# A change to a kernel

A Trainium2 kernel in raw Bass. Each change is traced through the code before it is run; then its result is given, and at the end why.

## The inputs

From the reference program:

~~~python
D_MODEL = 1024
BATCH = 1
SEQ = 2048
DEPTH = 1
DEC_BATCH = 1
DEC_SEQ = 32
PAST_LEN = 4096
CHUNK = 64
HEAD_DIM = 64
N_HEADS = 8
N_KV_HEADS = 2
GROUP = N_HEADS // N_KV_HEADS
ATTN_WIDTH = N_HEADS * HEAD_DIM
KV_WIDTH = N_KV_HEADS * HEAD_DIM
CONV_WIDTH = D_MODEL // 2
MIX_WIDTH = ATTN_WIDTH + CONV_WIDTH
IN_COLS = ATTN_WIDTH + 2 * KV_WIDTH + 2 * CONV_WIDTH
WINDOW = 128
WINDOW_CHUNKS = WINDOW // CHUNK
ROT_DIM = HEAD_DIM // 4
ROPE_THETA = 500000.0
ATTN_SCALE = HEAD_DIM ** -0.5
CONV_K = 31
FFN_CONV_K = 3
D_FF = 2816
PLE_DIM = 256
LN_EPS = 1e-5
DEEPNORM_ALPHA = (2.0 * DEPTH) ** 0.25
DEEPNORM_BETA = (8.0 * DEPTH) ** -0.25
kernel_name = 'hybrid_streaming_conformer_swa_step'
_drawn_inputs = setup_inputs
def setup_inputs(seed: int = 0) -> dict:
    key = jax.random.key(seed)
    ks = jax.random.split(key, 26)
    def nrm(k, shape, scale):
        return jax.random.normal(k, shape, jnp.float32) * scale
    return {
        'x_prompt': nrm(ks[0], (BATCH, SEQ, D_MODEL), 1.0),
        'x_sample': nrm(ks[1], (DEC_BATCH, DEC_SEQ, D_MODEL), 1.0),
        'p_prompt': nrm(ks[2], (DEPTH, BATCH, SEQ, PLE_DIM), 1.0),
        'p_sample': nrm(ks[3], (DEPTH, DEC_BATCH, DEC_SEQ, PLE_DIM), 1.0),
        'cache_attn_k': nrm(ks[4], (DEPTH, DEC_BATCH, WINDOW, N_KV_HEADS, HEAD_DIM), 1.0),
        'cache_attn_v': nrm(ks[5], (DEPTH, DEC_BATCH, WINDOW, N_KV_HEADS, HEAD_DIM), 1.0),
        'state_conv': nrm(ks[6], (DEPTH, DEC_BATCH, CONV_K - 1, CONV_WIDTH), 0.5),
        'state_ffn_conv': nrm(ks[7], (DEPTH, DEC_BATCH, FFN_CONV_K - 1, 2 * D_FF), 1.0),
        'w_in': nrm(ks[8], (DEPTH, D_MODEL, IN_COLS), D_MODEL ** -0.5),
        'attn_sinks': nrm(ks[9], (DEPTH, N_HEADS), 0.5),
        'conv_dw_w': nrm(ks[10], (DEPTH, CONV_K, CONV_WIDTH), CONV_K ** -0.5),
        'conv_dw_b': nrm(ks[11], (DEPTH, CONV_WIDTH), 0.02),
        'conv_ln_g': 1.0 + nrm(ks[12], (DEPTH, CONV_WIDTH), 0.02),
        'conv_ln_b': nrm(ks[13], (DEPTH, CONV_WIDTH), 0.02),
        'w_out': nrm(ks[14], (DEPTH, MIX_WIDTH, D_MODEL), MIX_WIDTH ** -0.5 * DEEPNORM_BETA),
        'ln1_g': 1.0 + nrm(ks[15], (DEPTH, D_MODEL), 0.02),
        'ln1_b': nrm(ks[16], (DEPTH, D_MODEL), 0.02),
        'w_up': nrm(ks[17], (DEPTH, D_MODEL, 2 * D_FF), D_MODEL ** -0.5),
        'ffn_dw_w': nrm(ks[18], (DEPTH, FFN_CONV_K, 2 * D_FF), FFN_CONV_K ** -0.5),
        'ffn_dw_b': nrm(ks[19], (DEPTH, 2 * D_FF), 0.02),
        'w_down': nrm(ks[20], (DEPTH, D_FF, D_MODEL), D_FF ** -0.5 * DEEPNORM_BETA),
        'ln2_g': 1.0 + nrm(ks[21], (DEPTH, D_MODEL), 0.02),
        'ln2_b': nrm(ks[22], (DEPTH, D_MODEL), 0.02),
        'w_pe': nrm(ks[23], (DEPTH, PLE_DIM, D_MODEL), PLE_DIM ** -0.5 * DEEPNORM_BETA),
        'w_pg': nrm(ks[24], (DEPTH, D_MODEL, D_MODEL), D_MODEL ** -0.5),
        'b_pg': nrm(ks[25], (DEPTH, D_MODEL), 0.02),
    }
def setup_inputs(seed=0):
    import zlib
    import numpy as np
    out = dict(_drawn_inputs(seed))
    spreads = {}
    factors = {'attn_sinks': 32.859,
     'conv_dw_b': 6.604,
     'conv_ln_g': 21.598,
     'conv_ln_b': 21.584,
     'ln1_g': 2.805,
     'ln1_b': 2.827,
     'ffn_dw_b': 7.32,
     'ln2_g': 7.561,
     'ln2_b': 7.76,
     'b_pg': 64.0}
    for name, (base, spread) in spreads.items():
        noise = np.random.default_rng([zlib.crc32(name.encode()), seed]).standard_normal(out[name].shape)
        drawn = base * np.exp(spread * noise) if base else spread * noise
        out[name] = jnp.asarray(drawn.astype(out[name].dtype))
    for name, factor in factors.items():
        out[name] = (out[name] * factor).astype(out[name].dtype)
    return out
~~~

## The kernel

This version passes the check below. Parts that the changes do not touch are left out, as marked.

~~~python
import numpy as np
import concourse.bass as bass
from concourse import mybir
F32 = mybir.dt.float32
F32R = mybir.dt.float32r
ALU = mybir.AluOpType
ACT = mybir.ActivationFunctionType
AX = mybir.AxisListType
P = 128
D_MODEL, SEQ, DEC, PAST = 1024, 2048, 32, 4096
CHUNK, HD, N_HEADS, N_KV, WINDOW = 64, 64, 8, 2, 128
ROT, THETA = HD // 4, 500000.0
ATTN_W, KV_W, CONV_W = N_HEADS * HD, N_KV * HD, D_MODEL // 2
CONV_K, FFN_K, D_FF, PLE = 31, 3, 2816, 256
EPS, ALPHA, SCALE = 1e-5, 2.0 ** 0.25, HD ** -0.5
TOKENS = SEQ + DEC
KB = D_MODEL // P
HB = ATTN_W // P
FB = D_FF // P
# ... lines 20 to 26 stand in the diff
GAP = LENS[LAST]
SMP = GAP + FHALO
WIDTH = LENS[:LAST] + [SMP + DEC]
WM = max(WIDTH)
# ... lines 31 to 42 stand in the diff
    PARAMS[_n] = _at
    _at += _w
PARAM_COLS = _at
GLU = list(range(2 * HB))
KVQ = list(range(2 * HB, 2 * HB + 2 + HB))
IN_K, IN_V, IN_Q = 2 * HB, 2 * HB + 1, 2 * HB + 2
LATE = [IN_K] + list(range(IN_Q, IN_Q + HB))
N_IN = IN_Q + HB
PARTS = [list(range(0, 8)), list(range(8, 16)), list(range(16, FB))]
PANEL = {"in": 0, "out": N_IN, "pg": N_IN + KB, "u": N_IN + 2 * KB, "d": N_IN + 2 * KB + 2 * FB,
# ... lines 53 to 59 stand in the diff
def plan():
    out = []
    def stage(*what):
        out.append(what)
    def mix_at(t, k):
        if k == 0:
            stage("vt", t)
        for u in range(UNITS[t]):
            for n, name in enumerate(("scores", "divide", "turn", "mixed")):
                if k == 1 + 4 * u + n:
                    stage(name, t, u)
        if k == 5 + 4 * (UNITS[t] - 1) + 1:
# ... lines 72 to 78 left out
            stage("taps", t, *taps[k])
        if k in (7, 12, 20):
            stage("conv_in", t, {7: 1, 12: 2, 20: 3}[k])
        for name, n in (("tree", 25), ("mean", 26), ("centre", 26), ("square", 27), ("sqtree", 28), ("var", 29),
# ... lines 83 to 89 stand in the diff
            c, k = left[0]
            if k == 31:
                stage("conv_in", 0, c)
            m = min(n, k)
            stage("taps", 0, c, m)
            left[0][1] -= m
# ... lines 96 to 119 stand in the diff
    stage("conv_add", 0, 3)
    stage("tree", "cln", 0)
    stage("out_half", 0)
    stage("first_mean", HB - 1, HB)
    stage("out_half", 1)
# ... lines 125 to 131 stand in the diff
            stage("out", i, m)
            if ("ln1", i) in RUNNING and m:
                stage("run", i, m)
        stage("tree", "ln1", i)
        fill = [("d", i - 1, 2, m) for m in range(KB)] if i else [("in", 1, g) for g in LATE]
        if 1 <= i < LAST:
            stage("x_load", i + 1)
            fill += [("in", i + 1, g) for g in GLU + KVQ]
        if 1 <= i < LAST:
# ... lines 141 to 144 left out
            if i == LAST - 1:
# ... lines 146 to 179 left out
        for k, two_groups in enumerate(slots):
# ... lines 181 to 198 left out
            if i < LAST:
                mix_at(i + 1, k)
            else:
                for name, *some in late.get(k, ()):
                    stage(name, "ln2", i - 1, *some)
    for m in range(KB):
        stage("d", LAST, 2, m)
# ... lines 206 to 208 left out
    stage("tree", "ln2", LAST)
    stage("last_norm")
    return out
PLAN = plan()
ORDER = [e for e in PLAN if e[0] in MAIN]
# ... lines 214 to 220 stand in the diff
PIECES = [slice(k, k + 2) for k in range(0, KB, 2)]
# ... lines 222 to 228 stand in the diff
    return sum(HB if e == ("cln", 0) else len(pieces(*e)) for e in list(LN_NO)[:n])
def ready_before(t):
    return sum(len(pieces("ln1", i)) for i in range(t))
def pieces(name, t):
    return PIECES if (name, t) in RUNNING + SPREAD else [slice(0, HB if name == "cln" else KB)]
# ... lines 234 to 238 left out
def f_slot(t, j):
    return (t * (FB + PB) + j) % FS
def unit_no(t, u):
    return sum(UNITS[:t]) + u
class Chain:
    def __init__(self, eng, sem):
        self.eng, self.sem, self.n = eng, sem, 0
    def step(self, ins):
        ins.then_inc(self.sem, 1)
        self.n += 1
    def wait(self):
        self.eng.wait_ge(self.sem, self.n)
def build(nc, I, O):
    sem = nc.alloc_semaphore
    at = [-(-nc.sbuf_base // 32) * 32]
    def place(name, cols, dt=F32, offset=None):
        size = int(np.prod(cols)) * 4
        if offset is None:
            offset = at[0]
            at[0] += -(-size // 32) * 32
        return nc.alloc_sbuf_tensor_at(name, [P, *cols], dt, offset=offset)
    HW = FHALO + WM
# ... lines 261 to 263 left out
    h_raw = place("h_raw", [KB, HW], F32, offset=h_base)
    a_hi = place("a_hi", [KB, WM], F32R)
    a_lo, a_raw = [], []
    for half in range(2):
        a_base = at[0]
        a_lo.append(place(f"a_lo{half}", [HB, WM], F32R))
        a_raw.append(place(f"a_raw{half}", [HB, WM], F32, offset=a_base))
    res = place("res", [KB, WM])
# ... lines 272 to 278 stand in the diff
    f_base = at[0]
    f_lo = place("f_lo", [FS, WM], F32R)
    x1_raw = place("x1_raw", [KB, WM], F32, offset=f_base)
    g_in = place("g_in", [HB, G_COLS])
    gate = place("gate", [2, WM])
    acc = place("acc", [2, WM])
    u_base = at[0]
# ... lines 286 to 299 stand in the diff
    ident = place("ident", [P])
    mean8 = place("mean8", [P])
    mean4 = place("mean4", [P])
    h_keep = place("h_keep", [KB, FHALO])
# ... lines 304 to 317 stand in the diff
        return par[:, PARAMS[name] + k:PARAMS[name] + k + 1]
    pe_main = sem("pe_main")
    raw_in = [sem(f"raw_in{k}") for k in range(RS)]
    w_hi_done, w_lo_done = sem("w_hi_done"), sem("w_lo_done")
    first_hi, first_lo = sem("first_hi"), sem("first_lo")
    const_in, const_set, zero_set, state_in, cache_in = (
# ... lines 324 to 330 stand in the diff
    conv_in, conv_read, conv_done, halo_done = sem("conv_in"), sem("conv_read"), sem("conv_done"), sem("halo_done")
    z_done, down_done, sig_done, ple_done, ple_added = (
        sem(n) for n in ("z_done", "down_done", "sig_done", "ple_done", "ple_added"))
    tap0_done, taps_done, silu_done, prod_done, f_hi_done, f_lo_done, kept_done = (
        sem(n) for n in ("tap0_done", "taps_done", "silu_done", "prod_done", "f_hi_done", "f_lo_done", "kept_done"))
    sum_done, mean_done, centred, sq_done, sqsum_done, var_done, std_done, scaled, affine_done = (
        sem(n) for n in ("sum_done", "mean_done", "centred", "sq_done", "sqsum_done", "var_done", "std_done", "scaled",
                         "affine_done"))
    hi_done, h_halo, h_ready, mix_lo, att_hi, att_lo = (
        sem(n) for n in ("hi_done", "h_halo", "h_ready", "mix_lo", "att_hi", "att_lo"))
    vt_done, vtok_done, mask_set, s_done, neg_max, exp_done, prob_done, turn_done, probt_done, o_done, att_done = (
        sem(n) for n in ("vt_done", "vtok_done", "mask_set", "s_done", "neg_max", "exp_done", "prob_done", "turn_done",
                         "probt_done", "o_done", "att_done"))
    end_act, end_dve = sem("end_act"), sem("end_dve")
    dve_step, act_step = sem("dve_step"), sem("act_step")
    y_out, rows_out, cache_out = sem("y_out"), sem("rows_out"), sem("cache_out")
# ... lines 347 to 353 left out
    def taken(eng, e):
# ... lines 355 to 359 left out
        elif kind == "in":
            eng.wait_ge(qk_done, t * (1 + HB) + (k - IN_V if k >= IN_Q else 0) + 1)
# ... lines 362 to 373 left out
            eng.wait_ge(ple_added, t * KB + k + 1)
    def prompt_and_sample(t, prompt_at, sample_at):
        return [(0, prompt_at, LENS[t])] + ([(SMP, sample_at, DEC)] if t == LAST else [])
    def windows(t):
# ... lines 378 to 384 stand in the diff
            return a_raw[1][:, :, 0:w], a_hi[:, HB:KB, 0:w], a_lo[1][:, :, 0:w], HB, w
        if name == "ln1":
            c = slice(FHALO, FHALO + w)
            return h_raw[:, :, c], h_hi[:, :, c], h_lo[:, :, c], KB, w
        return res[:, :, 0:w], None, None, KB, w
    with nc.Block() as block:
        @block.sync
        def _(sp):
            def load_behind(n):
# ... lines 394 to 404 stand in the diff
                        sp.dma_start(x1_raw[:, b, 0:WIDTH[1]],
                                     I["xT"].rearrange("(b p) t -> p b t", p=P)[:, b, STARTS[1]:STARTS[1] + WIDTH[1]]
                                     ).then_inc(x1_in, 16)
                if n == N_IN:
                    for m in range(XS):
                        sp.dma_start(xres[:, m, 0:WIDTH[0]], I["xT"][m * P:m * P + P, 0:WIDTH[0]]).then_inc(xres_in[m], 16)
                if n == 2 * N_IN:
                    sp.dma_start(O["ks"][:, 0:WINDOW - DEC], I["kc"][:, DEC:]).then_inc(cache_out, 16)
                    sp.dma_start(O["vs"][:, 0:WINDOW - DEC], I["vc"][:, DEC:]).then_inc(cache_out, 16)
            for n, e in enumerate(ORDER):
                if n >= RS:
                    sp.wait_ge(w_lo_done, n - RS + 1)
                if n == 1:
                    sp.wait_ge(x_in[0], 16)
                w = blocks_in(e) * P
                sp.dma_start(w_raw[:, n % RS, 0:w], I["panels"][panel_of(e), :, 0:w]).then_inc(raw_in[n % RS], 16)
                load_behind(n)
            last = LAST % 2
            sp.wait_ge(qk_done, NT * (1 + HB))
            sp.wait_ge(v_done, NT)
            sp.dma_start(O["kp"], k_ext[:, last, K_CACHE - WINDOW:K_CACHE]).then_inc(rows_out, 16)
            sp.dma_start(O["vp"], v_ext[:, last, K_CACHE - WINDOW:K_CACHE]).then_inc(rows_out, 16)
            sp.dma_start(O["ks"][:, WINDOW - DEC:], k_ext[:, last, K_SMP:K_SMP + DEC]).then_inc(rows_out, 16)
            sp.dma_start(O["vs"][:, WINDOW - DEC:], v_ext[:, last, K_SMP:K_SMP + DEC]).then_inc(rows_out, 16)
            sp.wait_ge(glu_done, NT * HB)
            sp.wait_ge(state_in, 16)
            sp.dma_start(O["glast"][:, 0], g_in[:, :, G_STATE - HALO:G_STATE]).then_inc(rows_out, 16)
            sp.dma_start(O["glast"][:, 1], g_in[:, :, G_END - HALO:G_END]).then_inc(rows_out, 16)
            sp.wait_ge(kept_done, 2 * FB)
            sp.dma_start(O["ulast"], u_last[:]).then_inc(rows_out, 16)
            y = O["yT"].rearrange("(b p) t -> p b t", p=P)
            for half in range(2):
                b = slice(HB * half, HB * half + HB)
                sp.wait_ge(end_act, LAST_ACT if half else HB)
                if half:
                    sp.wait_ge(end_dve, KB - LAST_ACT)
                for tok, c, cnt in prompt_and_sample(LAST, STARTS[LAST], SEQ):
                    sp.dma_start(y[:, b, c:c + cnt], res[:, b, tok:tok + cnt]).then_inc(y_out, 16)
            sp.wait_ge(rows_out, 7 * 16)
            sp.wait_ge(cache_out, 2 * 16)
            sp.wait_ge(y_out, 16 * (NT + 3))
        @block.gpsimd
        def _(pool):
# ... lines 448 to 455 left out
            for n, e in enumerate(ORDER):
                w = blocks_in(e) * P
                pool.wait_ge(w_hi_done if n else first_hi, n + 1)
                for half, c in enumerate((slice(0, w // 2), slice(w // 2, w))):
                    if n == 0 and half:
                        pool.wait_ge(w_hi_done, 1)
                    ins = pool.tensor_tensor(w_lo[:, n % WS, c], w_raw[:, n % RS, c], w_hi[:, n % WS, c].bitcast(F32),
# ... lines 463 to 467 left out
        def _(pe):
# ... lines 469 to 494 left out
            def out_half(m):
# ... lines 496 to 509 left out
            def group(e):
# ... lines 511 to 518 left out
                for k in range(done, len(xs)):
# ... lines 520 to 526 left out
                    mm = multiply(n, k, xs[k], out, k == 0, k == len(xs) - 1)
                mm.then_inc(pe_main, 1)
            def values_by_token(t):
# ... lines 530 to 538 left out
                for n, (c, keys) in enumerate(windows(t)):
                    mm = pe.transpose(ps[0:keys, AUX + n // 4, n % 4 * P:n % 4 * P + P], v_ext[:, t % 2, c:c + keys], ident[:])
                mm.then_inc(vt_done, 1)
            def scores(t, u):
                rows, keys, smp = unit(t, u)
                first = t == 0 and u == 0
                if u == 0:
                    pe.wait_ge(qk_done, (t + 1) * (1 + HB))
                    pe.wait_ge(vtok_done, t + 1)
                    if first:
                        pe.wait_ge(mask_set, 1)
                else:
                    pe.wait_ge(att_done, unit_no(t, u))
                for h in range(HB):
# ... lines 553 to 566 stand in the diff
                rows, keys, smp = unit(t, u)
                pe.wait_ge(prob_done, unit_no(t, u) + 1)
                for h in range(N_HEADS):
                    mm = pe.transpose(ps[0:keys, AUX + h // HB, h % HB * P:h % HB * P + rows], prob[0:rows, h, 0:keys],
                                      ident[0:rows, 0:rows])
# ... lines 572 to 583 stand in the diff
            def mean(name, t, done, arrived, b):
                ones = mean4 if name == "cln" else mean8
                if (name, t) in DIRECT:
                    sum_of_blocks(name, t, done, b, ones)
# ... lines 588 to 590 left out
            def sum_of_blocks(name, t, done, b, ones):
# ... lines 592 to 600 left out
                for k in range(nb):
                    if k == nb - 1 and name == "ln1" and done is mean_done:
                        pe.wait_ge(z_done, (t + 1) * KB)
                    mm = pe.matmul(ps[:, b, 0:w], ones[:], z[:, k, :], start=k == 0, stop=k == nb - 1)
                mm.then_inc(done, 1)
            def first_mean(lo, hi):
                w = WIDTH[0]
                if lo == 0:
                    pe.wait_ge(att_done, unit_no(0, UNITS[0]))
                pe.wait_ge(conv_done, hi)
                for c in range(lo, hi):
                    mm = pe.matmul(ps[:, AUX, 0:w], mean4[:], a_raw[1][:, c, 0:w], start=c == 0, stop=c == HB - 1)
                if hi == HB:
                    mm.then_inc(mean_done, 1)
            def first_variance():
                w = WIDTH[0]
                for c in range(HB):
                    pe.wait_ge(sq_done, c + 1)
                    mm = pe.matmul(ps[:, AUX + 1, 0:w], mean4[:], sq[:, c, 0:w], start=c == 0, stop=c == HB - 1)
                mm.then_inc(var_done, 1)
            def last_mean(m):
# ... lines 622 to 624 left out
                pe.wait_ge(down_done, (LAST * 3 + 2) * KB + m + 1)
                mm = pe.matmul(ps[:, AUX, 0:w], mean8[:], res[:, m, 0:w], start=m == 0, stop=m == KB - 1)
                if m == KB - 1:
                    mm.then_inc(mean_done, 1)
            def last_variance():
                w = WIDTH[LAST]
                for k in range(KB):
                    if k % 2 == 0:
                        pe.wait_ge(sq_done, END + k // 2 + 1)
                    mm = pe.matmul(ps[:, AUX + 1, 0:w], mean8[:], sq[:, k, 0:w], start=k == 0, stop=k == KB - 1)
# ... lines 635 to 661 left out
        def _(act):
            steps = Chain(act, act_step)
            def cast(n):
                w = blocks_in(ORDER[n]) * P
                act.wait_ge(raw_in[n % RS], 16 * (n // RS + 1))
                if n >= WS:
                    act.wait_ge(pe_main, n - WS + 1)
                act.copy(w_hi[:, n % WS, 0:w], w_raw[:, n % RS, 0:w]).then_inc(w_hi_done, 1)
            def load_x(t):
                src = I["xT"].rearrange("(b p) t -> p b t", p=P)[:, :, STARTS[t]:STARTS[t] + WIDTH[t]]
                if t:
                    computed(act, ("out", t - 1, KB - 1))
                for k in range(2):
                    act.dma_start(a_raw[k][:, :, 0:WIDTH[t]], src[:, HB * k:HB * k + HB]).then_inc(x_in[k], 16)
                if t == LAST:
                    act.wait_ge(halo_done, LAST * HB)
                    act.dma_start(g_in[:, :, G_STATE:G_SMP], I["g_state"]).then_inc(state_in, 16)
                    act.wait_ge(att_done, unit_no(LAST - 1, 0))
                    act.dma_start(k_ext[:, t % 2, K_CACHE:K_SMP], I["kc"][:, WINDOW - CHUNK:]).then_inc(cache_in, 16)
                    act.dma_start(v_ext[:, t % 2, K_CACHE:K_SMP], I["vc"][:, WINDOW - CHUNK:]).then_inc(cache_in, 16)
            def split_x(t, *halves):
# ... lines 683 to 698 stand in the diff
                    act.wait_ge(z_done, n - XS + 1)
                if m == 0 and t:
                    act.wait_ge(p_lo, t)
                act.dma_start(xres[:, n % XS, 0:WIDTH[t]], I["xT"][m * P:m * P + P, STARTS[t]:STARTS[t] + WIDTH[t]]
                              ).then_inc(xres_in[n % XS], 16)
            def take_in(e):
# ... lines 705 to 712 left out
                elif k == IN_V:
                    if t:
                        before = LENS[t - 1]
                        act.wait_ge(qk_done, (t - 1) * (1 + HB) + 1)
# ... lines 717 to 723 left out
            def conv_input(t, c):
# ... lines 725 to 733 left out
                act.copy(ps[:, CONV_BANK, 0:cols], g_in[:, c, 0:cols]).then_inc(conv_in, 1)
                if t < LAST:
                    act.wait_ge(conv_in, n + 1)
                    act.copy(g_in[:, c, 0:HALO], g_in[:, c, LENS[t]:LENS[t] + HALO]).then_inc(halo_done, 1)
            def first_tap(e):
# ... lines 739 to 742 left out
                src, n = ps[:, bank(e), :], t * FB + j
# ... lines 744 to 751 left out
                elif t == 0:
                    act.wait_ge(qk_done, 2 * (1 + HB))
                if j == 0 and 0 < t < LAST:
                    act.wait_ge(qk_done, (t + 2) * (1 + HB))
# ... lines 756 to 762 left out
            def f_high(t, j):
# ... lines 764 to 766 left out
                act.copy(f_hi[:, f_slot(t, j), 0:WIDTH[t]], ps[:, bank(("u", t, 2 * j + 1)), 0:WIDTH[t]]).then_inc(f_hi_done, 1)
# ... lines 768 to 775 left out
            def load_p(t):
                for k in range(PB):
                    act.wait_ge(z_done, (t + 1) * KB)
                    act.dma_start(xres[:, k, 0:WIDTH[t]],
                                  I["pT"][k * P:k * P + P, STARTS[t]:STARTS[t] + WIDTH[t]]).then_inc(p_in, 16)
            def split_p(t):
                act.wait_ge(p_in, 16 * PB * (t + 1))
                for k in range(PB):
                    slot_read(t * (FB + PB) + FB + k - FS)
                    ins = act.copy(f_hi[:, f_slot(t, FB + k), 0:WIDTH[t]], xres[:, k, 0:WIDTH[t]])
                ins.then_inc(p_hi, 1)
            def ple_gate(e):
                _, t, m = e
                n = t * KB + m
                computed(act, e)
                if n >= 2:
                    act.wait_ge(ple_done, n - 1)
                act.activation(gate[:, n % 2, 0:WIDTH[t]], ps[:, bank(e), 0:WIDTH[t]], ACT.Sigmoid, bias=prm("b_pg", m)
# ... lines 794 to 804 stand in the diff
                act.wait_ge(neg_max, unit_no(t, u) + 1)
                act.activation(sesk[0:rows], ssk[0:rows], ACT.Exp)
                for h in range(N_HEADS):
                    ins = act.activation(prob[0:rows, h, 0:keys], ps[0:rows, AUX + h // HB, h % HB * P:h % HB * P + keys],
                                         ACT.Exp, bias=snm[0:rows, h:h + 1], scale=SCALE, accum_out=ssum[0:rows, h:h + 1])
                ins.then_inc(exp_done, 1)
            def take_turned(t, u):
                rows, keys, smp = unit(t, u)
                act.wait_ge(turn_done, unit_no(t, u) + 1)
                for b in range(2):
                    ins = act.copy(prob_t[0:keys, HB * b:HB * b + HB, 0:rows],
                                   ps[0:keys, AUX + b, :].rearrange("p (h q) -> p h q", h=HB)[:, :, 0:rows])
                ins.then_inc(probt_done, 1)
            def take_mixed(t, u):
                rows, keys, smp = unit(t, u)
                act.wait_ge(o_done, unit_no(t, u) + 1)
                if u == 0:
                    computed(act, ("in", t, N_IN - 1))
                    if t == LAST:
                        act.copy(a_raw[0][:, :, GAP:SMP], zero[:])
                if smp:
# ... lines 826 to 833 stand in the diff
                act.copy(a_hi[:, 0:HB, 0:WIDTH[t]], a_raw[0][:, :, 0:WIDTH[t]]).then_inc(att_hi, 1)
            def squares(name, t):
                z, hi, lo, nb, w = ln_of(name, t)
                for n, b in enumerate(pieces(name, t)):
                    act.wait_ge(centred, signals(LN_NO[name, t]) + n + 1)
                    act.activation(sq[:, b, 0:w], z[:, b, :], ACT.Square).then_inc(sq_done, 1)
            def load_functions(func):
                steps.wait()
                steps.step(act.activation(spare[:, 0:1], eps[:, 0:1], func))
            def root(name, t):
# ... lines 844 to 847 left out
                act.activation(ps[:, AUX + 1, 0:w], ps[:, AUX + 1, 0:w], ACT.Sqrt, bias=eps[:, 0:1]).then_inc(std_done, 1)
            def high(name, t):
                z, hi, lo, nb, w = ln_of(name, t)
                act.wait_ge(affine_done, signals(LN_NO[name, t]) + 1)
                act.copy(hi, z).then_inc(hi_done, 1)
            def affine(name, t, *some):
# ... lines 854 to 858 left out
                parts = pieces(name, t)
                for n in some or range(len(parts)):
# ... lines 861 to 866 left out
                    if (name, t) in RUNNING:
                        act.wait_ge(affine_done, before + n + 1)
                        act.copy(hi[:, b, :], z[:, b, :]).then_inc(hi_done, 1)
                if name != "ln2" or n < len(parts) - 1:
                    return
                act.wait_ge(affine_done, before + len(parts))
                y = O["yT"].rearrange("(b p) t -> p b t", p=P)
                act.dma_start(y[:, :, STARTS[t]:STARTS[t] + LENS[t]], res[:, :, 0:LENS[t]]).then_inc(y_out, 16)
            def first_norm():
# ... lines 876 to 883 left out
                for c in range(HB):
# ... lines 885 to 888 left out
                    act.copy(a_hi[:, HB + c, 0:w], r).then_inc(hi_done, 1)
            def last_norm():
# ... lines 891 to 896 left out
                act.activation(ps[:, AUX + 1, 0:w], ps[:, AUX + 1, 0:w], ACT.Sqrt, bias=eps[:, 0:1]).then_inc(std_done, 1)
# ... lines 898 to 907 left out
            act.copy(w_hi[:, 0, 0:w], w_raw[:, 0, 0:w]).then_inc(first_hi, 1)
            split_x(0, 0)
            act.copy(w_hi[:, 0, w:2 * w], w_raw[:, 0, w:2 * w]).then_inc(w_hi_done, 1)
# ... lines 911 to 913 left out
            for e in PLAN:
                what = e[0]
                if what in MAIN:
# ... lines 917 to 924 left out
                    if e == ("in", 0, N_IN - 1):
                        act.wait_ge(const_in, 16 * CONSTS)
                        act.wait_ge(zero_set, 1)
                        act.copy(h_lo[:, :, 0:FHALO], h_keep[:])
                        act.copy(h_hi[:, :, 0:FHALO], h_keep[:]).then_inc(h_halo, 1)
                    if what == "out" and e[2] + XS < KB:
                        load_xres(e[1], e[2] + XS)
# ... lines 932 to 938 stand in the diff
                    for m in range(XS):
                        load_xres(e[1], m)
                elif what == "conv_in":
# ... lines 942 to 950 left out
                elif what == "vt":
                    tokens_of_values(e[1])
                elif what == "scores":
# ... lines 954 to 969 left out
                    high(*e[1:])
                elif what == "first_norm":
                    first_norm()
# ... lines 973 to 986 stand in the diff
                            ins.then_inc(x_lo, 1)
                ins.then_inc(x_lo, 1)
            def take_in(e, now=False):
                _, t, k = e
                w, src = WIDTH[t], ps[:, bank(e), :]
                if k < IN_K and k % 2:
# ... lines 993 to 997 left out
                    for tok, col, cnt in prompt_and_sample(t, HALO, G_SMP):
                        ins = dve.tensor_tensor(g_in[:, c, col:col + cnt], src[:, tok:tok + cnt],
                                                gate[:, n % 2, tok:tok + cnt], ALU.mult)
                    ins.then_inc(glu_done, 1)
                elif k >= IN_K and k != IN_V and (t != 1 or now):
# ... lines 1003 to 1018 stand in the diff
                    ins.then_inc(qk_done, 1)
            def take_out(e):
                _, t, m = e
                w, n = WIDTH[t], t * KB + m
                computed(dve, e)
                if m == 0 and t:
                    before = WIDTH[t - 1]
                    own.step(dve.tensor_copy(h_lo[:, :, 0:FHALO], h_lo[:, :, before:before + FHALO]))
                    own.wait()
                    dve.tensor_copy(h_hi[:, :, 0:FHALO], h_hi[:, :, before:before + FHALO]).then_inc(h_halo, 1)
                    dve.wait_ge(h_halo, t + 1)
                dve.wait_ge(xres_in[n % XS], 16 * (n // XS + 1))
                dve.scalar_tensor_tensor(h_raw[:, m, FHALO:FHALO + w], xres[:, n % XS, 0:w], ALPHA, ps[:, bank(e), 0:w],
                                         ALU.mult, ALU.add).then_inc(z_done, 1)
            def later_taps(e):
                _, t, b = e
                w, half, n = WIDTH[t], b % 2, t * FB + b // 2
                blk, src, dst = PARAMS["ffn_w"] + 4 * b, ps[:, bank(e), :], u_out[:, n % 2, half, 0:w]
                dve.wait_ge(tap0_done, t * 2 * FB + b + 1)
                own.step(dve.scalar_tensor_tensor(dst, src[:, 1:1 + w], par[:, blk + 1:blk + 2], dst, ALU.mult, ALU.add))
                own.wait()
                dve.scalar_tensor_tensor(dst, src[:, 2:2 + w], par[:, blk + 2:blk + 3], dst, ALU.mult, ALU.add
                                         ).then_inc(taps_done, 1)
            def product(t, j):
# ... lines 1043 to 1046 left out
                dve.tensor_tensor(both, both, u_out[:, n % 2, 1, 0:w], ALU.mult).then_inc(prod_done, 1)
            def f_low(t, j):
                n, w, s = t * FB + j, WIDTH[t], f_slot(t, j)
                dve.wait_ge(f_hi_done, n + 1)
                dve.tensor_tensor(f_lo[:, s, 0:w], ps[:, bank(("u", t, 2 * j + 1)), 0:w], f_hi[:, s, 0:w].bitcast(F32),
                                  ALU.subtract).then_inc(f_lo_done, 1)
            def split_p(t):
                dve.wait_ge(p_hi, t + 1)
                for k in range(PB):
                    s, w = f_slot(t, FB + k), WIDTH[t]
                    ins = dve.tensor_tensor(f_lo[:, s, 0:w], xres[:, k, 0:w], f_hi[:, s, 0:w].bitcast(F32), ALU.subtract)
# ... lines 1058 to 1088 left out
            def taps(t, c, count):
                n, w = t * HB + c, G_SMP - HALO + DEC if t == LAST else WIDTH[t]
                both = (res[:, 2 * c, :], res[:, 2 * c + 1, :]) if t == 0 else (acc[:, 0, :], acc[:, 1, :])
                first = len(marks)
                if first == 0:
                    dve.wait_ge(conv_in, n + 1)
                for k in range(first, first + count):
# ... lines 1096 to 1099 left out
                    dst, src = both[k % 2][:, 0:w], ps[:, CONV_BANK, k:k + w]
                    cw = prm("conv_w", c * CONV_K + k)
                    if k >= 2:
                        dve.wait_ge(dve_step, marks[k - 2])
                        ins = dve.scalar_tensor_tensor(dst, src, cw, dst, ALU.mult, ALU.add)
# ... lines 1105 to 1115 left out
            def convolved(t, c):
# ... lines 1117 to 1123 left out
                for tok, col, cnt in prompt_and_sample(t, 0, G_SMP - HALO):
                    ins = dve.tensor_tensor(a_raw[1][:, c, tok:tok + cnt], odd[:, col:col + cnt], even[:, col:col + cnt], ALU.add)
# ... lines 1126 to 1129 left out
            def maxima(t, u):
                rows, keys, smp = unit(t, u)
# ... lines 1132 to 1135 left out
                src = ps[0:rows, AUX:AUX + 2, :].rearrange("p b (h k) -> p (b h) k", h=HB)[:, :, 0:keys]
# ... lines 1137 to 1143 left out
            def divide(t, u):
                rows, keys, smp = unit(t, u)
# ... lines 1146 to 1158 left out
            def tree(src, nb, w, done):
                while nb > 1:
                    nb //= 2
                    ins = dve.tensor_tensor(sq[:, 0:nb, 0:w], src[:, 0:nb, :], src[:, nb:2 * nb, :], ALU.add)
                    src = sq[:, :, 0:w]
# ... lines 1164 to 1188 left out
            def running_sum(t, m):
# ... lines 1190 to 1196 left out
                ins = dve.tensor_tensor(total, h_raw[:, 0, c] if m == 1 else total, h_raw[:, m, c], ALU.add)
# ... lines 1198 to 1207 left out
            def scale(name, t, *some):
                z, hi, lo, nb, w = ln_of(name, t)
                std = ps[:, AUX + 1, 0:w]
                parts = pieces(name, t)
# ... lines 1212 to 1226 left out
            def first_norm():
# ... lines 1228 to 1237 left out
                for c in range(HB):
                    z = a_raw[1][:, c, 0:w]
                    dve.tensor_tensor(z, z, std, ALU.mult).then_inc(scaled, 1)
# ... lines 1241 to 1244 left out
            def last_norm():
# ... lines 1246 to 1254 left out
                own.wait()
                dve.wait_ge(centred, END + len(PIECES))
                for b in PIECES:
                    z = res[:, b, 0:w]
                    dve.tensor_tensor(z, z, std.unsqueeze(1).broadcast_to([P, 2, w]), ALU.mult).then_inc(scaled, 1)
                dve.wait_ge(scaled, END + len(PIECES))
                for k in range(LAST_ACT, KB):
                    r = res[:, k, 0:w]
                    dve.tensor_scalar(r, r, prm("ln2_g", k), prm("ln2_b", k), ALU.mult, ALU.add).then_inc(end_dve, 1)
            split_x(0)
            dve.wait_ge(const_in, 16 * CONSTS)
            for e in PLAN:
# ... lines 1267 to 1275 left out
                elif what == "d":
                    take_down(e)
                elif what == "pe":
                    take_ple(e)
# ... lines 1280 to 1286 stand in the diff
                    convolved(*e[1:])
                elif what == "vt" and e[1] == 0:
                    dve.wait_ge(vtok_done, 1)
                    for b in range(2):
                        ins = dve.memset(ps[0:CHUNK, AUX + b, :].rearrange("p (h k) -> p h k", h=HB)[:, :, 0:CHUNK], NEG)
# ... lines 1292 to 1298 left out
                elif what == "scores":
# ... lines 1300 to 1326 left out
def panels_of(w_in, w_out, w_pg, w_pe, w_up, w_down):
# ... lines 1328 to 1333 left out
    rows = np.concatenate(heads + [np.arange(CONV_W) + ATTN_W])
# ... lines 1335 to 1343 left out
def tables():
# ... lines 1345 to 1348 left out
    cos, sin = np.ones((P, TOKENS), np.float32), np.zeros((P, TOKENS), np.float32)
# ... lines 1350 to 1358 left out
def kernel(**inputs):
# ... lines 1360 to 1363 left out
    cos, sin = tables()
# ... lines 1365 to 1383 left out
    ins = {k: nc.dram_tensor(f"in_{k}", v.shape, mybir.dt.from_np(v.dtype), kind="ExternalInput").ap() for k, v in arrays.items()}
# ... lines 1385 to 1390 left out
    rows = lambda t: t.T.reshape(1, 1, WINDOW, N_KV, HD)
# ... lines 1392 to 1395 left out
~~~

## The check

Each version is built for the chip and then run in the instruction-level simulator with its race detector on. The run must end, and the outputs must be finite and agree with the reference within bounds. A version can fail by a data race, a semaphore race, a deadlock, NaN or inf, wrong values, a read of memory that it has not written, or a refusal by the build. The simulator fills memory that was never written with NaN and refuses most reads of bytes that still belong to an earlier tile.

## Change 1, to the kernel above

~~~diff
--- before.py
+++ after.py
@@ -20,7 +20,7 @@
 PB = PLE // P
 HALO, FHALO = CONV_K - 1, FFN_K - 1
 NEG = -1e30
-LENS = [256, 384, 384, 384, 384, 256]
+LENS = [384, 448, 448, 448, 320]
 NT = len(LENS)
 LAST = NT - 1
 STARTS = [sum(LENS[:t]) for t in range(NT)]
@@ -31,12 +31,12 @@
 COLS = SEQ + FHALO + DEC
 K_CACHE = CHUNK + GAP
 K_SMP = K_CACHE + CHUNK
-K_COLS = CHUNK + WM
+K_COLS = max(CHUNK + WM, K_SMP + DEC)
 G_STATE = HALO + GAP
 G_SMP = G_STATE + HALO
 G_END = G_SMP + DEC
 G_COLS = HALO + WM
-UNITS = [n // P for n in LENS[:LAST]] + [LENS[LAST] // P + 1]
+UNITS = [-(-n // P) for n in LENS[:LAST]] + [-(-LENS[LAST] // P) + 1]
 PARAMS, _at = {}, 0
 for _n, _w in (("conv_w", HB * CONV_K), ("conv_b", HB), ("cln_g", HB), ("cln_b", HB), ("ln1_g", KB), ("ln1_b", KB),
                ("ln2_g", KB), ("ln2_b", KB), ("b_pg", KB), ("sinks", N_HEADS), ("ffn_w", 2 * FB * 4)):
@@ -53,7 +53,7 @@
          "pe": N_IN + 2 * KB + 2 * FB + 3 * KB}
 PANELS = PANEL["pe"] + KB
 MAIN = ("in", "out", "u", "d", "pg", "pe")
-MB, WS, RS, FS, XS = 5, 5, 3, 9, 3
+MB, WS, RS, FS, XS = 5, 4, 3, 9, 2
 CONV_BANK, AUX = 5, 6
 RUNNING = (("ln1", LAST),)
 SPREAD = (("ln2", LAST - 1),)
@@ -83,7 +83,6 @@
                         ("root", 29), ("scale", 30), ("affine", 31), ("high", 31), ("lo", 32)):
             if k == n:
                 stage(name, "cln", t)
-    head_taps = {1: 7, 2: 7, 3: 6, 4: 7, 5: 6, 6: 7, 7: 5, 8: 3, 9: 1, 10: 2, 11: 2, 12: 2, 13: 2}
     left = [[0, 31], [1, 31], [2, 31], [3, 31]]
     def first_taps(n):
         while n and left:
@@ -96,24 +95,29 @@
             n -= m
             if not left[0][1]:
                 left.pop(0)
-    for g in GLU + KVQ:
+    first = GLU[:4] + KVQ + GLU[4:]
+    head_taps = [0, 6, 7, 6, 2, 7, 2, 2, 2, 2, 7, 6, 5, 2]
+    ahead = {10: [("vt", 0)], 12: [("scores", 0, 0)]}
+    after = {11: [("x_split", 1, 0)], 12: [("x_split", 1, 1), ("x_low", 1, 0)], 13: [("x_low", 1, 1), ("divide", 0, 0)]}
+    for n, g in enumerate(first):
+        for what in ahead.get(n, ()):
+            stage(*what)
         stage("in", 0, g)
-        first_taps(head_taps.get(g, 0))
-        if g == 7:
-            stage("x_split", 1)
-        if g == IN_V:
-            stage("x_low", 1)
-    ahead = {0: [("vt", 0)], 1: [("scores", 0, 0)], 4: [("turn", 0, 0)], 5: [("mixed", 0, 0)], 6: [("scores", 0, 1)]}
-    after = {2: [("divide", 0, 0)], 3: [("conv_add", 0, 0), ("conv_add", 0, 1)], 7: [("divide", 0, 1), ("conv_add", 0, 2)],
-             8: [("turn", 0, 1)]}
+        for what in after.get(n, ()):
+            stage(*what)
+        first_taps(head_taps[n])
+    ahead = {1: [("turn", 0, 0)], 2: [("mixed", 0, 0)], 3: [("scores", 0, 1)], 5: [("turn", 0, 1)], 6: [("mixed", 0, 1)],
+             7: [("scores", 0, 2)]}
+    after = {1: [("table", 1)], 3: [("conv_add", 0, 0), ("conv_add", 0, 1)], 4: [("divide", 0, 1)],
+             7: [("conv_add", 0, 2)], 8: [("divide", 0, 2), ("turn", 0, 2)]}
     for n, g in enumerate(GLU + [IN_V]):
         for what in ahead.get(n, ()):
             stage(*what)
         stage("in", 1, g)
         for what in after.get(n, ()):
             stage(*what)
-        first_taps((9, 5, 9, 9, 11, 7, 11, 6, 0)[n])
-    stage("mixed", 0, 1)
+        first_taps((9, 8, 9, 4, 6, 9, 9, 4, 0)[n])
+    stage("mixed", 0, 2)
     stage("first_mean", 0, HB - 1)
     stage("att_split", 0)
     first_taps(1000)
@@ -125,7 +129,6 @@
     stage("out_half", 2)
     stage("first_norm")
     stage("out_half", 3)
-    stage("out_half", 4)
     stage("lo", "cln", 0)
     for i in range(NT):
         for m in range(KB):
@@ -214,7 +217,7 @@
 NUM = {e: n for n, e in enumerate(ORDER)}
 DIRECT = (("ln1", 0),)
 PIECED = (("cln", 0), ("ln2", LAST))
-HALVES = 5
+HALVES = 4
 LN_NO = {e[1:]: n for n, e in enumerate([e for e in PLAN if e[0] == "tree"])}
 LAST_NO = LN_NO["ln2", LAST]
 LAST_ACT = 5
@@ -222,7 +225,7 @@
 GROUPS = len(ORDER)
 assert len(NUM) == GROUPS == NT * PANELS
 def cast_behind(n):
-    return min(n + (4 if n < 6 else WS if n < 8 else WS + 1), GROUPS)
+    return min(n + (WS - 1 if n < 6 else WS if n < 8 else WS + 1), GROUPS)
 SUM_NO = {e: n for n, e in enumerate([e for e in LN_NO if e not in DIRECT + PIECED])}
 assert LN_NO["cln", 0] == 0
 def signals(n):
@@ -272,7 +275,7 @@
     w_raw = place("w_raw", [RS, 1024])
     w_hi = place("w_hi", [WS, 1024], F32R)
     w_lo = place("w_lo", [WS, 1024], F32R)
-    q = place("q", [2, HB, WM])
+    q = place("q", [HB, WM])
     k_ext = place("k_ext", [2, K_COLS])
     v_ext = place("v_ext", [2, K_COLS])
     f_hi = place("f_hi", [FS, WM], F32R)
@@ -286,14 +289,18 @@
     u_out = place("u_out", [2, 2, WM])
     turned = place("turned", [2, WM], offset=u_base)
     xres = place("xres", [XS, WM])
-    cos = place("cos", [2, WM])
-    sin = place("sin", [2, WM])
+    cos = place("cos", [WM])
+    sin = place("sin", [WM])
     sq_base = at[0]
     sq = place("sq", [KB, WM])
     prob = place("prob", [N_HEADS, P], offset=sq_base)
     prob_t = place("prob_t", [N_HEADS, P], offset=sq_base + N_HEADS * P * 4)
-    v_tok = place("v_tok", [6, P], offset=sq_base + 2 * N_HEADS * P * 4)
-    assert (2 * N_HEADS + 6) * P <= KB * WM
+    v_tok = place("v_tok", [8, P], offset=sq_base + 2 * N_HEADS * P * 4)
+    small_base = sq_base + (2 * N_HEADS + 8) * P * 4
+    smx, smax, snm, ssk, ssum, sesk, sden, sinv = (
+        place(name, [N_HEADS], offset=small_base + 32 * n)
+        for n, name in enumerate(("smx", "smax", "snm", "ssk", "ssum", "sesk", "sden", "sinv")))
+    assert (2 * N_HEADS + 8) * P + 8 * N_HEADS <= KB * WM
     par = place("par", [PARAM_COLS])
     u_state = place("u_state", [2 * FB, FHALO])
     u_last = place("u_last", [2, 2 * FB, FHALO])
@@ -304,14 +311,6 @@
     zero = place("zero", [HB, FHALO])
     eps = place("eps", [1])
     spare = place("spare", [1])
-    smx = place("smx", [N_HEADS])
-    smax = place("smax", [N_HEADS])
-    snm = place("snm", [N_HEADS])
-    ssk = place("ssk", [N_HEADS])
-    ssum = place("ssum", [N_HEADS])
-    sesk = place("sesk", [N_HEADS])
-    sden = place("sden", [N_HEADS])
-    sinv = place("sinv", [N_HEADS])
     assert at[0] <= nc.sbuf_usable_end, (at[0], nc.sbuf_usable_end)
     ps = nc.alloc_psum_tensor("ps", [P, 8, 512], F32)
     def prm(name, k=0):
@@ -324,7 +323,7 @@
         sem(n) for n in ("const_in", "const_set", "zero_set", "state_in", "cache_in"))
     x_in = [sem("x_in0"), sem("x_in1")]
     x1_in, x_hi, x_lo = sem("x1_in"), sem("x_hi"), sem("x_lo")
-    table_in = [sem("table_in0"), sem("table_in1")]
+    table_in = sem("table_in")
     xres_in = [sem(f"xres_in{k}") for k in range(XS)]
     p_in, p_hi, p_lo = sem("p_in"), sem("p_hi"), sem("p_lo")
     gate_done, glu_done, qk_done, v_done = (sem(n) for n in ("gate_done", "glu_done", "qk_done", "v_done"))
@@ -378,7 +377,7 @@
         return [(CHUNK * c, P) for c in range(LENS[t] // CHUNK)] + ([(K_CACHE, CHUNK + DEC)] if t == LAST else [])
     def unit(t, u):
         smp = t == LAST and u == UNITS[t] - 1
-        return (DEC, CHUNK + DEC, True) if smp else (P, P, False)
+        return (DEC, CHUNK + DEC, True) if smp else (min(P, LENS[t] - u * P), P, False)
     def ln_of(name, t):
         w = WIDTH[t]
         if name == "cln":
@@ -394,11 +393,9 @@
                 if n == RS - 1:
                     for name, dst in (("par", par[:]), ("ident", ident[:]), ("u_state", u_state[:])):
                         sp.dma_start(dst, I[name]).then_inc(const_in, 16)
-                for t, after in ((0, 4), (1, 10)):
-                    if n == after:
-                        c = slice(STARTS[t], STARTS[t] + WIDTH[t])
-                        sp.dma_start(cos[:, t, 0:WIDTH[t]], I["cos"][:, c]).then_inc(table_in[t], 16)
-                        sp.dma_start(sin[:, t, 0:WIDTH[t]], I["sin"][:, c]).then_inc(table_in[t], 16)
+                if n == RS:
+                    sp.dma_start(cos[:, 0:WIDTH[0]], I["cos"][:, 0:WIDTH[0]]).then_inc(table_in, 16)
+                    sp.dma_start(sin[:, 0:WIDTH[0]], I["sin"][:, 0:WIDTH[0]]).then_inc(table_in, 16)
                 for half, after in ((0, 6), (1, 8)):
                     if n == after:
                         b = slice(HB * half, HB * half + HB)
@@ -553,14 +550,14 @@
                     for kv in range(N_KV):
                         r = slice(HD * kv, HD * kv + HD)
                         if smp:
-                            mm = pe.matmul(ps[0:DEC, AUX + kv, h * P:h * P + keys], q[r, t % 2, h, SMP:SMP + DEC],
+                            mm = pe.matmul(ps[0:DEC, AUX + kv, h * P:h * P + keys], q[r, h, SMP:SMP + DEC],
                                            k_ext[r, t % 2, K_CACHE:K_CACHE + keys], start=True, stop=True)
                             continue
-                        for ab in range(2):
+                        for ab in range(rows // CHUNK):
                             none = CHUNK if first and ab == 0 else 0
                             c = u * P + ab * CHUNK
                             mm = pe.matmul(ps[CHUNK * ab:CHUNK * ab + CHUNK, AUX + kv, h * P + none:(h + 1) * P],
-                                           q[r, t % 2, h, c:c + CHUNK], k_ext[r, t % 2, c + none:c + P],
+                                           q[r, h, c:c + CHUNK], k_ext[r, t % 2, c + none:c + P],
                                            start=True, stop=True)
                 mm.then_inc(s_done, 1)
             def turn(t, u):
@@ -572,12 +569,13 @@
                 mm.then_inc(turn_done, 1)
             def mixed(t, u):
                 rows, keys, smp = unit(t, u)
-                n = DEC if smp else CHUNK
+                n = min(rows, CHUNK)
+                window = LENS[t] // CHUNK if smp else 2 * u
                 pe.wait_ge(probt_done, unit_no(t, u) + 1)
                 for kv in range(N_KV):
-                    for ab in range(1 if smp else 2):
+                    for ab in range(rows // n):
                         mm = pe.matmul(ps[HD * kv:HD * kv + HD, AUX, ab * HB * CHUNK:ab * HB * CHUNK + HB * n],
-                                       v_tok[0:keys, 2 * u + ab, HD * kv:HD * kv + HD],
+                                       v_tok[0:keys, window + ab, HD * kv:HD * kv + HD],
                                        prob_t[0:keys, HB * kv:HB * kv + HB, CHUNK * ab:CHUNK * ab + n],
                                        start=True, stop=True)
                 mm.then_inc(o_done, 1)
@@ -683,16 +681,18 @@
                 w = WIDTH[t]
                 if t == 1:
                     act.wait_ge(x1_in, 32)
-                    act.copy(f_hi[:, 0:KB, 0:w], x1_raw[:, :, 0:w]).then_inc(x_hi, 1)
+                    for k in halves:
+                        b = slice(HB * k, HB * k + HB)
+                        act.copy(f_hi[:, b, 0:w], x1_raw[:, b, 0:w]).then_inc(x_hi, 1)
                 else:
                     for k in halves or range(2):
                         act.wait_ge(x_in[k], 16 * max(1, t))
                         act.copy(a_hi[:, HB * k:HB * k + HB, 0:w], a_raw[k][:, :, 0:w]).then_inc(x_hi, 1)
             def load_table(t):
                 w = WIDTH[t]
-                act.wait_ge(qk_done, (t - 1) * (1 + HB))
-                act.dma_start(cos[:, t % 2, 0:w], I["cos"][:, STARTS[t]:STARTS[t] + w]).then_inc(table_in[t % 2], 16)
-                act.dma_start(sin[:, t % 2, 0:w], I["sin"][:, STARTS[t]:STARTS[t] + w]).then_inc(table_in[t % 2], 16)
+                act.wait_ge(qk_done, t * (1 + HB))
+                act.dma_start(cos[:, 0:w], I["cos"][:, STARTS[t]:STARTS[t] + w]).then_inc(table_in, 16)
+                act.dma_start(sin[:, 0:w], I["sin"][:, STARTS[t]:STARTS[t] + w]).then_inc(table_in, 16)
             def load_xres(t, m):
                 n = t * KB + m
                 if n >= XS:
@@ -794,11 +794,13 @@
                                ).then_inc(sig_done, 1)
             def tokens_of_values(t):
                 act.wait_ge(vt_done, t + 1)
-                n = len(windows(t))
+                n = LENS[t] // CHUNK
                 ins = act.copy(v_tok[:, 0:4, :], ps[:, AUX, :].rearrange("p (c d) -> p c d", c=4))
                 if n > 4:
-                    keys = windows(t)[-1][1]
-                    ins = act.copy(v_tok[0:keys, 4:n, :], ps[0:keys, AUX + 1, 0:(n - 4) * P].rearrange("p (c d) -> p c d", d=P))
+                    ins = act.copy(v_tok[:, 4:n, :], ps[:, AUX + 1, 0:(n - 4) * P].rearrange("p (c d) -> p c d", d=P))
+                if t == LAST:
+                    keys = CHUNK + DEC
+                    ins = act.copy(v_tok[0:keys, n, :], ps[0:keys, AUX + n // 4, n % 4 * P:n % 4 * P + P])
                 ins.then_inc(vtok_done, 1)
             def exps(t, u):
                 rows, keys, smp = unit(t, u)
@@ -826,8 +828,8 @@
                     src = ps[:, AUX, 0:HB * DEC].rearrange("p (b q) -> p b q", b=HB)
                     dst = a_raw[0][:, :, SMP:SMP + DEC]
                 else:
-                    src = ps[:, AUX, :].rearrange("p (a b q) -> p a b q", a=2, b=HB)
-                    dst = a_raw[0][:, :, u * P:u * P + P].rearrange("p b (a q) -> p a b q", a=2)
+                    src = ps[:, AUX, 0:HB * rows].rearrange("p (a b q) -> p a b q", b=HB, q=CHUNK)
+                    dst = a_raw[0][:, :, u * P:u * P + rows].rearrange("p b (a q) -> p a b q", q=CHUNK)
                 act.copy(dst, src).then_inc(att_done, 1)
             def split_attention(t):
                 act.wait_ge(att_done, unit_no(t, UNITS[t]))
@@ -932,7 +934,7 @@
                 elif what == "x_load":
                     load_x(e[1])
                 elif what == "x_split":
-                    split_x(e[1])
+                    split_x(*e[1:])
                 elif what == "table":
                     load_table(e[1])
                 elif what == "xres":
@@ -973,14 +975,18 @@
         @block.vector
         def _(dve):
             own = Chain(dve, dve_step)
-            def split_x(t):
+            def split_x(t, *halves):
                 w = WIDTH[t]
                 if t == 1:
-                    dve.wait_ge(x_hi, 3)
-                    ins = dve.tensor_tensor(f_lo[:, 0:KB, 0:w], x1_raw[:, :, 0:w], f_hi[:, 0:KB, 0:w].bitcast(F32), ALU.subtract)
+                    for k in halves:
+                        b = slice(HB * k, HB * k + HB)
+                        dve.wait_ge(x_hi, 3 + k)
+                        ins = dve.tensor_tensor(f_lo[:, b, 0:w], x1_raw[:, b, 0:w], f_hi[:, b, 0:w].bitcast(F32), ALU.subtract)
+                    if halves[-1] == 0:
+                        return
                 else:
                     for k in range(2):
-                        dve.wait_ge(x_hi, (2 * t if t else 1) + k)
+                        dve.wait_ge(x_hi, 2 * t + 1 + k)
                         ins = dve.tensor_tensor(a_lo[k][:, :, 0:w], a_raw[k][:, :, 0:w],
                                                 a_hi[:, HB * k:HB * k + HB, 0:w].bitcast(F32), ALU.subtract)
                         if t == 0 and k == 0:
@@ -1003,16 +1009,18 @@
                     j = k - IN_V if k >= IN_Q else 0
                     n = t * (1 + HB) + j
                     if j == 0:
-                        dve.wait_ge(table_in[t % 2], 32 * (t // 2 + 1))
+                        dve.wait_ge(table_in, 32 * (t + 1))
                         parts = [(tok, cnt, k_ext[:, t % 2, c:c + cnt]) for tok, c, cnt in prompt_and_sample(t, CHUNK, K_SMP)]
                     else:
-                        parts = [(0, w, q[:, t % 2, j - 1, 0:w])]
+                        parts = [(0, w, q[:, j - 1, 0:w])]
+                        if t and j == 1:
+                            dve.wait_ge(att_done, unit_no(t, 0))
                     computed(dve, e)
                     tmp = turned[:, n % 2, 0:w]
                     own.step(dve.stream_shuffle(tmp, src[:, 0:w], SHUFFLE))
                     own.wait()
-                    own.step(dve.tensor_tensor(src[:, 0:w], src[:, 0:w], cos[:, t % 2, 0:w], ALU.mult))
-                    own.step(dve.tensor_tensor(tmp, tmp, sin[:, t % 2, 0:w], ALU.mult))
+                    own.step(dve.tensor_tensor(src[:, 0:w], src[:, 0:w], cos[:, 0:w], ALU.mult))
+                    own.step(dve.tensor_tensor(tmp, tmp, sin[:, 0:w], ALU.mult))
                     own.wait()
                     for tok, cnt, dst in parts:
                         ins = dve.tensor_tensor(dst, src[:, tok:tok + cnt], tmp[:, tok:tok + cnt], ALU.add)
@@ -1280,7 +1288,7 @@
                 elif what == "res_low":
                     add_low(e[1])
                 elif what == "x_low":
-                    split_x(e[1])
+                    split_x(*e[1:])
                 elif what == "taps":
                     taps(*e[1:])
                 elif what == "conv_add":
~~~

### Trace

**Step 1. The hunks in order.**
- `LENS`: five tiles; changes every width, `UNITS`, and the parity of `LAST`.
- `K_COLS`, `UNITS`: columns of `k_ext`/`v_ext`, rounded-up unit counts.
- `WS` 5→4, `XS` 3→2: weight and residual rings.
- Tile-0 schedule: K, V and Q before GLU[4:], new tap counts, split x stages.
- `HALVES` 4, `cast_behind`.
- `q`, `cos`, `sin` single; `v_tok` of 8; eight small tiles overlaid on `sq`; one `table_in`.
- `unit`, `scores`, `mixed`, `tokens_of_values`, `take_mixed`: 64-row units.
- `split_x` by halves, with new `x_hi` thresholds; `load_table` wait; new `att_done` wait before Q.

**Step 2. Widths.** 384+448+448+448+320 = 2048. GAP=320, SMP=322, and the last width is 354, so WM=448. A group with its halo has 450 columns. Conv input has at most 478, and the last tile ends at G_END=412. All fit the 512 fp32 of a bank. K_CACHE=384, K_SMP=448, K_COLS=max(512,480)=512. `kp` reads 256:384, the prompt's last 128 keys.

**Step 3. Space.** Allocations in bytes, taking the omitted h lines as `h_hi` and `h_lo` of [KB, HW]: h 28800, a_hi 14336, a_lo 14336, res 14336, w_raw 12288, w_hi and w_lo 32768, q 7168, k/v 8192, f 32256, g_in 7648, gate and acc 7168, u_out 7168, xres 3584, cos/sin 3584, sq 14336. The running sum is 207968. par is 360 columns, 1440; u_state 352, u_last 704, ident and means 1536, and the remainder 160. Total: 212160. The Trainium skill's SBUF page gives about 208 KiB usable, 212992. That leaves 832 bytes less the aligned base. It fits unless the base is larger, which the printed lines do not show.
The overlay: (16+8)·128 + 64 = 3136 elements, below 8·448 = 3584. The small tiles are elements 3072 to 3136, inside `sq` row 6.

**Step 4. Do 64-row units index correctly?** UNITS=[3,4,4,4,4]. For t=1, u=3: rows=64 and `range(rows // CHUNK)` is one trip. q columns are 384:448 and keys 384:512, exactly the end of `k_ext`. `mixed` reads window 6; `tokens_of_values` with n=7 wrote slots 4:7. For t=0, n=6 fills two banks. For t=4, windows 0..4 are prompt; the sample is window 5, transposed to bank AUX+1 column 128, 96 rows, and copied to `v_tok[0:96, 5]`. `mixed` uses `window = LENS[t] // CHUNK` = 5, with n=32 and one trip. Unit u=2 there has 64 rows and window 4. The `take_mixed` views hold 256 columns as a=1, b=4, q=64 on both sides. `take_turned` reads only the columns 0:rows that `turn` wrote. Bodies of `maxima` and `divide` are partly left out; the printed view starts with `ps[0:rows`.

**Step 5. Single q.** Could Q of tile t overwrite q while tile t-1's scores read it? At j=1 the vector queue waits `att_done` ≥ `unit_no(t, 0)`: 3, 7, 11, 15. Each value means every unit of t-1 has gone through scores. Can that wait hang? Tile 0's mixed(0,2) is staged before LATE of tile 1. Tile i's attention runs in iteration i-1, ahead of the Q groups of i+1. The count is reachable.

**Step 6. Single table.** `load_table(t)` waits `qk_done` ≥ 5t; that increment sits on the last addition, and the cosine/sine multiplications precede it through `own.wait()`. Table 1 is staged after group 15, while tile 0's Q3 is group 9. The vector queue waits 32(t+1), and each pair of DMAs starts only after the previous total has been consumed, so the 16-increments of two tables cannot mix. Stages for t≥2 are left out; in iteration i tile i's rotations are already done, and `first_tap` at t=0 itself requires `qk_done` 10.

**Step 7. x halves.** `x_hi` reaches 2 for tile 0, 3 and 4 for tile 1, 5 and 6 for tile 2. The waits are 1+k, 3+k, 5+k. `x_lo` still gains one for tile 1, because half 0 returns early. In place: `x1_raw` and `f_lo` share a base and row pitch; half 0 writes rows 0:4 and leaves rows 4:8 for the scalar copy. The tensor queue's operand waits are left out; a wait on `x_lo` keeps its old numbers.

**Step 8. Tile-0 reordering.** `take_mixed` waits only for ("in",0,13), now group 9, yet groups 10..13 read `a_lo[0]`, which `a_raw[0]` aliases. Does the write come early? It also waits `o_done` 1, from a tensor instruction after group 15, and matmuls complete in program order by the skill's TensorE page. Ordered. For `convolved` writing `a_raw[1]`: the vector queue took the odd GLU of group 13 first, which it could do only after that group was computed.
Taps: the head sum is 56; channel 0 ends at n=7 and channel 1 starts there, with its GLU pair finished at n=3. Before conv_add(0,1) there are 82 taps against 62 needed; before conv_add(0,2), 110 against 93.

**Step 9. AUX at tile 0.** vt before group 10, token copies, then the mask memset after `vtok_done`; scores wait for `mask_set`. Scores of units 1 and 2 wait `att_done` 1 and 2, and their mixed stages precede them. `first_mean` waits `att_done` 3.

**Step 10. Rings.** The outs start at group 23. After event 22 the casts reach 22+4=26, exactly four half groups, and cast 26 needs `pe_main` 23, which the tensor queue reaches before `out_half`. For xres, load n waits `z_done` n-1, the previous user of slot n%2. `load_p` uses slots 0 and 1, so PB=2 fits; the next tile's first load waits `p_lo`.

**Step 11. Small tiles on sq.** `v_tok` already shares row 6, and `scores` waits `vtok_done`, so `maxima` writes after the old sq readers if the v_tok copy does. Afterwards prob_done, turn, mixed and att_done order the last reads before sq is reused. Four units run to slot 16, attention split at 18, and the cln tree is at 25. Stages in the omitted lines between slots 13 and 17 are not shown.

**Step 12. Weighing.** No fault follows from the printed lines. Remaining exposure is 832 bytes of space, and unseen stages near the fourth unit. The riskiest new access is the overwrite of single `q`, closed by `dve.wait_ge(att_done, unit_no(t, 0))`. The forecast is a pass.

Verdict before the run: it passes the check (chance of passing: 80 in 100).

### Result

The version passed the check.

## Why change 1 passed

A near version deadlocked:

~~~text
DeadlockException: Deadlock detected!
simulate(): machine quiescent with 18 timeline(s) still parked — deadlock:
  core 0 I-1284: parked on SemWait { wait: SyncWait { sync_type: semaphore, id: 104, ant_name: Some("w_hi_done"), wait_mode: sem_ge_imm, wait_value: Some(28), wait_reg: None }, receive_overhead_ns: 35 }
  core 0 I-16674: parked on SemWait { wait: SyncWait { sync_type: semaphore, id: 100, ant_name: Some("pe_main"), wait_mode: sem_ge_imm, wait_value: Some(24), wait_reg: None }, receive_overhead_ns: 8 }
[cut]
~~~

From that version to this one:

~~~diff
--- before.py
+++ after.py
@@ -130,5 +130,4 @@
     stage("first_norm")
     stage("out_half", 3)
-    stage("out_half", 4)
     stage("lo", "cln", 0)
     for i in range(NT):
@@ -219,5 +218,5 @@
 DIRECT = (("ln1", 0),)
 PIECED = (("cln", 0), ("ln2", LAST))
-HALVES = 5
+HALVES = 4
 LN_NO = {e[1:]: n for n, e in enumerate([e for e in PLAN if e[0] == "tree"])}
 LAST_NO = LN_NO["ln2", LAST]
@@ -298,5 +297,9 @@
     prob_t = place("prob_t", [N_HEADS, P], offset=sq_base + N_HEADS * P * 4)
     v_tok = place("v_tok", [8, P], offset=sq_base + 2 * N_HEADS * P * 4)
-    assert (2 * N_HEADS + 8) * P <= KB * WM
+    small_base = sq_base + (2 * N_HEADS + 8) * P * 4
+    smx, smax, snm, ssk, ssum, sesk, sden, sinv = (
+        place(name, [N_HEADS], offset=small_base + 32 * n)
+        for n, name in enumerate(("smx", "smax", "snm", "ssk", "ssum", "sesk", "sden", "sinv")))
+    assert (2 * N_HEADS + 8) * P + 8 * N_HEADS <= KB * WM
     par = place("par", [PARAM_COLS])
     u_state = place("u_state", [2 * FB, FHALO])
@@ -309,12 +312,4 @@
     eps = place("eps", [1])
     spare = place("spare", [1])
-    smx = place("smx", [N_HEADS])
-    smax = place("smax", [N_HEADS])
-    snm = place("snm", [N_HEADS])
-    ssk = place("ssk", [N_HEADS])
-    ssum = place("ssum", [N_HEADS])
-    sesk = place("sesk", [N_HEADS])
-    sden = place("sden", [N_HEADS])
-    sinv = place("sinv", [N_HEADS])
     assert at[0] <= nc.sbuf_usable_end, (at[0], nc.sbuf_usable_end)
     ps = nc.alloc_psum_tensor("ps", [P, 8, 512], F32)
~~~

The easiest place to break is the run of half-built output groups. Each `out_half` takes the next weight slot, but its group's `pe_main` increment comes only after the halves.

Tile 0 has 14 groups and tile 1 has nine before the outs, so the halves are groups 23 to 26 with `HALVES = 4`. The cast of group n obeys `act.wait_ge(pe_main, n - WS + 1)`. With `WS` at 4, cast 26 needs `pe_main` 23, which group 22 gives. The four halves hold exactly the four slots.

The near version also staged `stage("out_half", 4)`, group 27. Its cast needs `pe_main` 24, the end of group 23, whose remaining multiplies are queued behind the fifth half. The message shows both ends: I-16674 waits for `pe_main` 24, likely that cast, and I-1284 waits for `w_hi_done` 28, likely a user of weights 27.

The kernel before the change also had `HALVES = 5`, but `WS` was 5, so cast 27 needed only `pe_main` 23. The rule comes from the code: unfinished groups held open at once may not exceed `WS`. The message confirms it.

The trace in hindsight. Step 10 decided it: outs from group 23, "exactly four half groups", cast 26 on `pe_main` 23. That is the relation the near version broke. It left out what a fifth half would do.

One slip, harmless: step 4 says "n=6 fills two banks"; six windows take 768 of 1024 columns, the second bank only half. The other counts hold on recount: 212160 bytes, 832 left before the base, 56 head taps, 82 and 110 taps before the two additions.

The pass settles the base doubt in step 3, since the assertion held. It also settles, for the simulator only, the stages step 11 could not see and the operand waits of step 7. Steps 4, 6, 7 and 11 rested partly on left-out lines; step 10's cast loop is also unprinted. A chip run: not run.

To carry over. When a weight ring shrinks, count the groups started but not finished before the first of them signals completion, and compare that count with the ring's slots using the cast's own wait.
